# A change to a kernel

A Trainium2 kernel in raw Bass. Each change is traced through the code before it is run; then its result is given, and at the end why.

## The inputs

From the reference program:

~~~python
D_MODEL = 1024
BATCH = 1
SEQ = 256
DEPTH = 2
HEAD_DIM = 64
D_MIX = D_MODEL
SSM_WIDTH = D_MIX // 4
SSM_CH = 16
SSM_GROUPS = SSM_WIDTH // SSM_CH
SSM_STATE = 64
ATTN_HEADS = (D_MIX - SSM_WIDTH) // (2 * HEAD_DIM)
MLA_HEADS = ATTN_HEADS
MLA_NOPE = HEAD_DIM
MLA_ROPE = HEAD_DIM // 2
MLA_V = HEAD_DIM
MLA_Q_RANK = 192
MLA_KV_RANK = 128
NSA_HEADS = ATTN_HEADS
NSA_KV_HEADS = 2
NSA_REP = NSA_HEADS // NSA_KV_HEADS
NSA_DIM = HEAD_DIM
CMP_BLOCK = 32
CMP_STRIDE = 16
SEL_BLOCK = 64
SEL_TOPN = 8
WINDOW = 256
REL_BUCKETS = 32
REL_MAX_DIST = 128
XATTN_HEADS = 4
XATTN_DIM = D_MODEL // XATTN_HEADS
MEM_TOKENS = 256
FF_DENSE = 2816
N_EXPERTS = 8
TOP_K = 2
FF_EXPERT = 3584
Q_BLOCK = 128
ROPE_THETA = 10000.0
EPS = 1e-6
NEG_INF = -1e30
FORCE = 1e9
N_DENSE = (DEPTH + 1) // 2
N_MOE = DEPTH // 2
MLA_WIDTH = MLA_HEADS * MLA_V
NSA_WIDTH = NSA_HEADS * NSA_DIM
IN_COLS = sum(IN_SPLITS)
kernel_name = "hymba_s5_mla_nsa_moe_trunk"
~~~

The reference program's inputs, by name, type and shape:

~~~text
x: float32 [1, 256, 1024]
mem: float32 [1, 256, 1024]
w_in: float32 [2, 1024, 1778]
w_out: float32 [2, 1024, 1024]
mix_norm: float32 [2, 1024]
out_norm: float32 [2, 1024]
ssm_a_re: float32 [2, 16, 64]
ssm_a_im: float32 [2, 16, 64]
ssm_b_re: float32 [2, 16, 64, 16]
ssm_b_im: float32 [2, 16, 64, 16]
ssm_c_re: float32 [2, 16, 16, 64]
ssm_c_im: float32 [2, 16, 16, 64]
ssm_d: float32 [2, 256]
ssm_log_dt: float32 [2, 16]
ssm_w_glu: float32 [2, 256, 256]
mla_q_norm: float32 [2, 192]
mla_w_uq: float32 [2, 192, 576]
mla_kv_norm: float32 [2, 128]
mla_w_ukv: float32 [2, 128, 768]
nsa_cmp_pe: float32 [2, 2, 32, 64]
nsa_cmp_w1: float32 [2, 2, 2048, 64]
nsa_cmp_w2: float32 [2, 2, 64, 64]
rel_bias: float32 [32, 6]
xattn_norm: float32 [2, 1024]
mem_norm: float32 [2, 1024]
xattn_wq: float32 [2, 1024, 1024]
xattn_wkv: float32 [2, 1024, 2048]
xattn_wo: float32 [2, 1024, 1024]
ffn_norm: float32 [2, 1024]
dense_w_gate: float32 [1, 1024, 2816]
dense_w_up: float32 [1, 1024, 2816]
dense_w_down: float32 [1, 2816, 1024]
moe_router: float32 [1, 1024, 8]
moe_w_gate: float32 [1, 8, 1024, 3584]
moe_w_up: float32 [1, 8, 1024, 3584]
moe_w_down: float32 [1, 8, 3584, 1024]
final_norm: float32 [1024]
~~~

## The kernel

This version passes the check below. Parts that the changes do not touch are left out, as marked.

~~~python
import math
from contextlib import ExitStack
import concourse.bass as bass
from concourse import mybir
import numpy as np
ALU = mybir.AluOpType
ACT = mybir.ActivationFunctionType
AX = mybir.AxisListType
F32 = mybir.dt.float32
F32R = mybir.dt.float32r
U32 = mybir.dt.uint32
I32 = mybir.dt.int32
P = 128
D = 1024
KD = D // P
T = 256
TT = T // P
L = 2
NH = 6
HD = 64
NOPE, ROPE = 64, 32
QK = NOPE + ROPE
NCMP = 15
CSTRIDE = 16
NPAIR = 16
XH = 4
FD, FE = 2816, 3584
NE = 8
PIECE = 256
DENSE_PIECES, MOE_PIECES = FD // PIECE, FE // PIECE
# ... lines 31 to 84 left out
PAIR_ORDER = (0, 3, 1, 4, 2, 5)
# ... lines 86 to 142 left out
class ExpertPass:
    def __init__(self, sems, turn):
        self.sems, self.turn = sems, turn
# ... lines 146 to 149 left out
def trunk(nc, x, mem, weights, lparams, consts, onehot, relb, fgain, out, scratch, biasline, routed, expert_out, mem_cols):
    with ExitStack() as ctx:
# ... lines 152 to 155 left out
        def over(name, shape, of, at=0):
# ... lines 157 to 162 left out
        row = sb("row", [P, TT, D])
# ... lines 164 to 171 left out
        ckvT = sb("ckvT", [P, T])
        qT = attn[0:QK, 0:NH * T].rearrange("p (h n) -> p h n", h=NH)
        kT = attn[0:QK, NH * T:2 * NH * T].rearrange("p (h n) -> p h n", h=NH)
        vm = sb("vm", [P, TT, 384])
        uT = sb("uT", [P, 2, T])
        qz = attn[:, 2 * NH * T:3 * NH * T].rearrange("p (h n) -> p h n", h=NH)
# ... lines 178 to 180 left out
        kc = attn[:, 3 * NH * T:4 * NH * T].rearrange("p (a b n) -> p a b n", a=2, b=3)
# ... lines 182 to 186 left out
        rt = sb("rt", [P, 2, 96])
        kcT = sb("kcT", [P, 16])
# ... lines 189 to 191 left out
        hidr = sb("hidr", [HD, 96])
# ... lines 193 to 216 left out
        def lpv(name):
            a, w = LP[name]
            return lp[:, a:a + w]
# ... lines 220 to 222 left out
        sin2 = cs("rope")[:, 32:64].rearrange("p (t c) -> p t c", t=2)
        half = cs("half")
        cols = lpv("cols")
# ... lines 226 to 232 stand in the diff
        rowf = row[:, :, :].rearrange("p t n -> p (t n)")
        z = rowf[:, 0:704].rearrange("p (t n) -> p t n", t=2)
        krp = rowf[:, 704:896].rearrange("p (t n) -> p t n", t=2)
        qrow = rowf[:, 896:2048].rearrange("p (t h n) -> p t h n", t=2, h=NH)
        prob = kc[:, :, :, :].rearrange("p a b n -> p (a b n)")[:, 0:1536].rearrange("p (b n) -> p b n", b=4)
        ftab = [[big[:, 0], big[:, 1]], [col, big[:, 1]]]
        columns = [colr, bigr]
        bigf = big[:, :, :, :].rearrange("p a b n -> p (a b n)")
        state = [g[:, 0], g[:, 1]] + [lpv("uq")[:, i * 512:(i + 1) * 512].rearrange("p (c n) -> p c n", c=2) for i in range(2)]
# ... lines 242 to 251 left out
        w1f = lpv("w1")
# ... lines 253 to 255 left out
        kcf = kc[:, :, :, :].rearrange("p a b n -> p (a b n)")
# ... lines 257 to 265 left out
        sums = small[:, 92:132]
# ... lines 267 to 361 left out
        def bank(name):
            if name in COLUMN_BANKS:
                return banks[COLUMN_BANKS[name]]
            return banks[(index(name) - len(COLUMN_BANKS)) % ROT]
# ... lines 366 to 394 left out
        def layer_chunk_upper(act, l, c):
# ... lines 396 to 401 left out
            act.activation(upper_slot(c), ring[:, c % RING, :], ACT.Copy).then_inc(wt_upper[l], 1)
# ... lines 403 to 409 left out
        def upper_part(act, land, first, c, turns, used, base, done):
# ... lines 411 to 414 left out
            act.activation(upper[:, third(q), :], ring[:, q % RING, :], ACT.Copy).then_inc(done, 1)
# ... lines 416 to 419 left out
        def dense_pe(pe, last_rows, last_columns):
            f0 = COMMON
            def part(i, half, n):
# ... lines 423 to 426 left out
                for t in range(TT):
# ... lines 428 to 431 left out
                    for k in range(4):
                        x = slice(t * P, (t + 1) * P)
# ... lines 434 to 440 left out
            def turn(i, n):
                pe.wait_ge(hid_done, TT * n + TT)
                for f in range(2):
                    for t in range(TT):
# ... lines 445 to 456 stand in the diff
                            w = slice(f * 1024 + nn * 512, f * 1024 + (nn + 1) * 512)
# ... lines 458 to 478 stand in the diff
                pe.wait_ge(hT_done, n + 1)
                up, lo = upper[:, third(q), :], lower[:, q % RING, :]
                for nn in range(2):
                    for t in range(TT):
                        for f in range(2):
                            x = slice(f * T + t * P, f * T + (t + 1) * P)
                            w = slice(f * 1024 + nn * 512, f * 1024 + (nn + 1) * 512)
# ... lines 486 to 500 left out
        before = cs("before")
# ... lines 502 to 531 left out
        N = MOE_PIECES
        def moe_pe(pe, m, used, first):
# ... lines 534 to 536 left out
            def part(i, half, buf, count):
                up, lo = operands(3 * i - 1 + half, count)
                for k in range(4):
                    w = slice(k * 512, (k + 1) * 512)
                    kk = 4 * half + k
                    ins = split_product(pe, banks[i % 2][:, :], xeu[buf][:, kk, :], xel[buf][:, kk, :], up[:, w], lo[:, w],
                                        half == 0 and k == 0, half == 1 and k == 3)
                ins.then_inc(used, 1)
            def turn(i, g):
                pe.wait_ge(m["hid"], m.at("hid", g + 1))
# ... lines 547 to 556 stand in the diff
                        ins = split_product(pe, banks[3 + nn][:, :], htu[:, i % 2, x], htl[:, i % 2, x], up[:, w], lo[:, w],
                                            start and f == 0, stop and f == 1)
                ins.then_inc(used, 1)
# ... lines 560 to 569 left out
            def turn_rows(e, buf, loads):
                pe.wait_ge(m[f"rows{buf}"], m.at(f"rows{buf}", 16 * loads))
                pe.wait_ge(m["xe"], m.at("xe", e))
                for k in range(KD):
                    ins = pe.transpose(banks[5 + k // 4][:, (k % 4) * P:(k % 4 + 1) * P], xr[:, buf, k * P:(k + 1) * P], ident)
# ... lines 575 to 580 left out
            def scatter_last():
                pe.wait_ge(m["y"], m.at("y", NE + 1))
                pe.wait_ge(m["oh"], m.at("oh", 1))
                for t in range(TT):
                    for nn in range(2):
# ... lines 586 to 599 stand in the diff
                with pe.Fori(1, N // 2 - 1) as r:
                    step(0, e, 2 * r, buf, buf)
                    step(1, e, 2 * r + 1, buf, buf)
                if loads is not None:
# ... lines 604 to 615 stand in the diff
                if half == 0:
                    pe.wait_ge(m["xe_half"], m.at("xe_half", 1))
                else:
# ... lines 619 to 621 left out
                for k in range(4):
                    w = slice(k * 512, (k + 1) * 512)
# ... lines 624 to 627 left out
            with pe.Fori(0, NE // 2 - 1) as pair:
# ... lines 629 to 634 left out
        def dense_act(act, first_features, last_features, next_steps, next_trigonometry):
            def up(c, r=0):
                first = c < 3 and isinstance(r, int)
                if first and c == 0:
                    wait_tile(act, 0, "xp3")
                upper_part(act, landed, COMMON, c, r, weights_used,
                           (None if c == 0 else RING + COMMON) if first else RING + COMMON + c - 2 + 6 * r, upper_done)
# ... lines 642 to 653 left out
            def copy_units(i, n):
# ... lines 655 to 657 left out
                act.activation(htu[:, i % 2, :], banks[7][:, :], ACT.Copy).then_inc(units_upper, 1)
            def step(i, n, r=0, chunks=3):
                copy_units(i, n)
                up(3 * i + 5, r)
                silu(i + 1, n + 1)
                for c in range(1, chunks):
                    up(3 * i + 5 + c, r)
# ... lines 665 to 685 left out
        def moe_act(act, m, used, base, land, first, features):
            def up(c, e, r=0):
                free = base + MOE_CHUNKS * e + c - 2 + 6 * r
                upper_part(act, land, first, c, e * (MOE_CHUNKS // RING) + r, used,
                           (None if c == 0 else base) if isinstance(e, int) and isinstance(r, int) and e == 0 and c < 3 else free,
                           m["upper"])
# ... lines 692 to 694 left out
            def copy_units(i, g):
                act.wait_ge(m["htr"], m.at("htr", g + 1))
                act.activation(htu[:, i % 2, 0:256], banks[2][:, 0:256], ACT.Copy).then_inc(m["ht_up"], 1)
            def copy_onehot():
                act.wait_ge(m["oh_t"], m.at("oh_t", 1))
                act.activation(ohT, banks[7][:, 0:256], ACT.Copy).then_inc(m["oh"], 1)
# ... lines 701 to 709 left out
            def expert_rows(e, chunks):
                act.wait_ge(used, base + chunks)
                act.wait_ge(m["ye_free"], m.at("ye_free", e + 1))
                for nn in range(2):
                    ins = act.activation(ye[:, nn * 512:(nn + 1) * 512], banks[3 + nn][:, :], ACT.Copy)
                ins.then_inc(m["y"], 1)
            def step(i, e, n, r=0, c=None, chunks=3):
                c = 3 * i + 5 if c is None else c
                g = N * e + n
                copy_units(i, g)
                up(c, e, r)
                silu(i + 1, g + 1)
                for j in range(1, chunks):
                    up(c + j, e, r)
            def expert(e, buf, more=True):
                step(0, e, 0)
                step(1, e, 1)
                with act.Fori(1, N // 2 - 1) as r:
                    step(0, e, 2 * r, r)
                    step(1, e, 2 * r + 1, r)
                if more:
                    gathered(e + 1, 1 - buf)
                    step(0, e, N - 2, c=3 * (N - 2) + 5)
                    step(1, e, N - 1, c=3 * (N - 1) + 5)
                    expert_rows(e, MOE_CHUNKS * e + 3 * N + 2)
                else:
                    copy_onehot()
                    step(0, e, N - 2, c=3 * (N - 2) + 5, chunks=1)
                    copy_units(1, N * e + N - 1)
# ... lines 739 to 743 left out
                act.wait_ge(used, base)
            up(0, 0)
            up(1, 0)
# ... lines 747 to 754 stand in the diff
                expert(2 * pair + 1, 1)
            expert(NE - 2, 0)
            expert(NE - 1, 1, more=False)
        def dense_dve(dve, last_half, next_angles, next_factors):
            def low(c, n=0):
                lower_part(dve, COMMON, c, upper_done, c + 1 + n, split_done)
# ... lines 761 to 770 left out
            def step(i, n, r=0, chunks=3):
                units(i, n)
                low(3 * i + 5, 6 * r)
                product(i + 1, n + 1)
                for c in range(1, chunks):
                    low(3 * i + 5 + c, 6 * r)
            low(0)
            last_half(low)
            low(2)
            product(0, 0)
            low(3)
            low(4)
            step(0, 0)
            step(1, 1)
            e = (DENSE_PIECES - 1) // 2 - 2
            with dve.Fori(1, e) as r:
# ... lines 787 to 796 left out
            for n in range(2):
                for t in range(TT):
# ... lines 799 to 803 left out
                    dve.tensor_tensor(hs, hs, banks[2 * t + n][:, :], ALU.add).then_inc(ffn_added, 1)
        def router_on_dve(dve):
# ... lines 806 to 814 left out
            def choose():
# ... lines 816 to 827 left out
                dve.tensor_tensor(sel, comb, oh1, ALU.add).then_inc(route, 1)
# ... lines 829 to 848 left out
        def moe_dve(dve, m, tile, first, choose, differences, shares):
# ... lines 850 to 863 left out
            def low(c, e, n=0):
                lower_part(dve, first, c, m["upper"], m.at("upper", MOE_CHUNKS * e + c + 1 + n), m["split"])
# ... lines 866 to 872 left out
            def step(i, e, n, r=0, c=None, chunks=3):
                c = 3 * i + 5 if c is None else c
                g = N * e + n
                units(i, g)
                low(c, e, 6 * r)
                product(i + 1, g + 1)
                for j in range(1, chunks):
                    low(c + j, e, 6 * r)
            def merge(j):
# ... lines 882 to 886 left out
                dve.scalar_tensor_tensor(h[:, t, :], fetched[:, 2 * t + c, :], w, h[:, t, :], ALU.mult, ALU.add).then_inc(m["merged"], 1)
            def expert(e, buf):
                step(0, e, 0)
                step(1, e, 1)
                with dve.Fori(1, N // 2 - 1) as r:
                    step(0, e, 2 * r, r)
                    step(1, e, 2 * r + 1, r)
                gathered(e + 1, 1 - buf)
                step(0, e, N - 2, c=3 * (N - 2) + 5)
                step(1, e, N - 1, c=3 * (N - 1) + 5)
            def expert_last(e):
                step(0, e, 0)
                step(1, e, 1)
                with dve.Fori(1, N // 2 - 3) as r:
                    step(0, e, 2 * r, r)
                    step(1, e, 2 * r + 1, r)
                for n in range(N - 6, N - 2):
                    step(n % 2, e, n, c=3 * n + 5)
                    merge(n - (N - 6))
                step(0, e, N - 2, c=3 * (N - 2) + 5, chunks=1)
                units(1, N * e + N - 1)
            def add_last():
                dve.wait_ge(m["merged"], m.at("merged", 4))
                for t in range(TT):
                    for nn in range(2):
# ... lines 912 to 914 left out
                        dve.scalar_tensor_tensor(hs, banks[(5, 6, 7, 2)[q]][:, :], comb[:, t, NE - 1:NE], hs,
                                                 ALU.mult, ALU.add).then_inc(m["added"], 1)
            low(0, 0)
            choose()
            onehot_first()
            differences()
            low(1, 0)
# ... lines 922 to 929 stand in the diff
                expert(2 * pair + 1, 1)
            expert(NE - 2, 0)
# ... lines 932 to 934 left out
        def moe_pool(pool, m, tile):
# ... lines 936 to 949 left out
            link(pool.tensor_scalar(base8, iota8, float(P), -float(P) * tile, ALU.mult, ALU.add))
            link(pool.tensor_tensor(slot8, rank, base8.unsqueeze(1).broadcast_to([P, TT, 8]), ALU.add))
            def pick(to, values):
# ... lines 953 to 955 left out
                for w in (4, 2, 1):
                    link(pool.tensor_tensor(picked[:, :, :, 0:w], picked[:, :, :, 0:w], picked[:, :, :, w:2 * w], ALU.add))
# ... lines 958 to 962 left out
            link(pool.tensor_tensor(pos4, pos4, src4, ALU.add))
# ... lines 964 to 987 left out
            for j in range(4):
                pool.indirect_dma_start(fetched[:, j, :], None, expert_out[:, :],
                                        bass.IndirectOffsetOnAxis(ap=from_slot[:, j:j + 1], axis=0)).then_inc(m["fetched"], 16)
# ... lines 991 to 1031 left out
        def _(pe):
            mm = pe.matmul
# ... lines 1034 to 1108 left out
            for l in range(L):
                xh = columns[l]
                if l == 0:
# ... lines 1112 to 1114 left out
                    mm(banks[3][0:NH, 0:384], pt[0:33, 1, 0:NH], pt[0:33, 0, 0:384], start=True, stop=True).then_inc(p_pe, 1)
# ... lines 1116 to 1140 left out
                def state_inputs(j):
                    name = f"bu{j}"
                    wait_free(pe, l, name)
                    for c in range(2):
                        ins = mm(bank(name)[:, c * T:(c + 1) * T], bt[:, j, c, :], uT[:, j // 4, :], start=True, stop=True)
                    finish(name, ins)
                def state_outputs(j):
                    pe.wait_ge(state_ready[l], j + 1)
                    y = yb[32 * (j % 4):32 * (j % 4) + 32, (j // 4) * T:(j // 4 + 1) * T]
                    mm(y, cp[:, 0, j, :], state[j % 4][:, 0, :], start=True, stop=False)
                    mm(y, cp[:, 1, j, :], state[j % 4][:, 1, :], start=False, stop=True).then_inc(g_free[l], 1)
# ... lines 1152 to 1159 left out
                wait_free(pe, l, "ckvT")
                b = bank("ckvT")
# ... lines 1162 to 1164 left out
                finish("ckvT", ins)
# ... lines 1166 to 1169 left out
                finish("kwT", ins)
                wait_drained(pe, l, "ck")
                wait_drained(pe, l, "cv")
# ... lines 1173 to 1182 stand in the diff
                for t in range(TT):
                    for name, a, n in ((f"qn{t}", 0, 384), (f"qr{t}", 384, 192)):
                        wait_free(pe, l, name)
                        for k in range(2):
                            ins = mm(bank(name)[:, 0:n], ql[:, k, t * P:(t + 1) * P], uq[:, k, a:a + n],
                                     start=(k == 0), stop=(k == 1))
                        finish(name, ins)
                state_inputs(1)
# ... lines 1191 to 1199 stand in the diff
                    ins = mm(bank(f"vm{t}")[:, 0:384], ckvT[:, t * P:(t + 1) * P], ukv[:, 384:768], start=True, stop=True)
                    finish(f"vm{t}", ins)
                pe.wait_ge(hid_ready[l], 1)
                wait_free(pe, l, "kcv")
                b = bank("kcv")
                mm(b[0:64, 0:16], w2[0:HD, 0, :], hid[:, 0, 0:16], start=True, stop=True)
                mm(b[64:128, 0:16], w2[0:HD, 0, :], hid[:, 0, 16:32], start=True, stop=True)
                ins = mm(b[0:96, 16:80], hidr[:, :], w2[0:HD, 1, :], start=True, stop=True)
# ... lines 1208 to 1213 left out
                for i in range(3):
                    wait_free(pe, l, f"qT{i}")
                    for hh in range(2):
                        for t in range(TT):
                            c = (hh * TT + t) * P
                            ins = pe.transpose(bank(f"qT{i}")[0:QK, c:c + P], qrow[:, t, 2 * i + hh, :], ident)
                    finish(f"qT{i}", ins)
# ... lines 1221 to 1229 stand in the diff
                wait_free(pe, l, "pcT")
                for t in range(TT):
                    ins = pe.transpose(bank("pcT")[0:96, t * P:(t + 1) * P], pc[:, t, :, :].rearrange("p h n -> p (h n)"), ident)
                finish("pcT", ins)
                wait_drained(pe, l, "pcT")
                for t in range(TT):
                    wait_free(pe, l, f"oc{t}")
                    ins = mm(bank(f"oc{t}")[:, 0:384], pcs[:, t * P:(t + 1) * P], vbd[:, :], start=True, stop=True)
                    finish(f"oc{t}", ins)
                def scores(*heads):
# ... lines 1240 to 1243 left out
                    for i in heads:
                        wait_free(pe, l, f"s{i}")
                        hh = head_of(i) % NH
                        if i < NH:
                            q, k = qT[:, hh, :], kT[:, hh, :]
                        else:
                            x = slice(64 * (hh // 3), 64 * (hh // 3) + 64)
                            q, k = qz[x, hh, :], (kslT if i < 2 * NH else kwnT)[x, :]
                        parts.append((f"s{i}", q, k))
                    for name, q, k in parts:
                        mm(bank(name)[:, 0:128], q[:, 0:128], k[:, 0:128], start=True, stop=True)
                    for name, q, k in parts:
                        finish(name, mm(bank(name)[:, 128:384], q[:, 128:256], k, start=True, stop=True))
                def outputs(i):
                    hh, gi = head_of(i) % NH, kv_group(head_of(i))
# ... lines 1259 to 1261 left out
                    if i < NH:
                        v = [vm[:, t, hh * 64:(hh + 1) * 64] for t in range(TT)]
# ... lines 1264 to 1269 left out
                    mm(ob[1][:, hh * 64:(hh + 1) * 64], p[:, 256:384], v[1], start=False, stop=True).then_inc(pe_note[l], 1)
# ... lines 1271 to 1402 left out
        def _(act):
# ... lines 1404 to 1409 left out
            def drained(ins):
                ins.then_inc(act_drained[l], 1)
# ... lines 1412 to 1426 left out
            def memory_scale():
                act.wait_ge(p_pool, 1)
                for t in range(TT):
                    A(memrows[:, t, :], memrows[:, t, :], ACT.Copy, scale=rstd[:, 6 + t:7 + t]).then_inc(p_act, 1)
            def memory_drain(i):
                act.wait_ge(p_pe, 1 + (2 if i == 0 else 4))
                A(memraw[:, 2 * i:2 * i + 2, :], banks[5 + i % 3][:, :], ACT.Copy).then_inc(p_act, 1)
# ... lines 1434 to 1442 left out
            for l in range(L):
                xh = columns[l]
                if l:
                    act.wait_ge(hid_done, TT * DENSE_PIECES)
                    act.wait_ge(ftab_ready[l], 1)
                    A(bigf[:, 2048:4096], rowf, ACT.Copy).then_inc(ftab_ready[l], 1)
# ... lines 1449 to 1467 left out
                drained(ins)
# ... lines 1469 to 1475 left out
                drained(ins)
# ... lines 1477 to 1486 left out
                for t in range(TT):
                    A(z[:, t, 0:192], z[:, t, 0:192], ACT.Copy, scale=rstd[:, 2 + t:3 + t])
                A(z[:, 0, 192:320], z[:, 0, 192:320], ACT.Copy, scale=rstd[:, 4:5])
                A(z[:, 1, 192:320], z[:, 1, 192:320], ACT.Copy, scale=rstd[:, 5:6]).then_inc(z_ready[l], 1)
# ... lines 1491 to 1495 left out
                for k in range(KD):
                    A(xh[:, k, :], memraw[:, k, :], ACT.Copy, scale=cols[:, C_MEM + k:C_MEM + k + 1]).then_inc(mem_upper[l], 1)
                wait_tile(act, l, "cqT")
                A(ql[:, 0, :], bank("cqT")[:, 0:256], ACT.Copy, scale=cols[:, C_QN:C_QN + 1])
                drained(A(ql[0:64, 1, :], bank("cqT")[0:64, 256:512], ACT.Copy, scale=cols[0:64, C_QN + 1:C_QN + 2]))
                wait_tile(act, l, "ckvT")
                A(ckvT[:, :], bank("ckvT")[:, 0:256], ACT.Copy, scale=cols[:, C_KVN:C_KVN + 1])
                act.wait_ge(ftab_ready[l], l + 1)
                drained(A(kT[64:96, :, :], bank("ckvT")[64:96, 256:512].unsqueeze(1).broadcast_to([32, NH, T]), ACT.Copy))
                wait_tile(act, l, "kwT")
                drained(A(kwnT[:, :], bank("kwT")[:, 0:256], ACT.Copy))
                wait_drained(act, l, "hid")
                link(A(hid[:, :, :], hid[:, :, :], ACT.Gelu_apprx_tanh))
                A(hidr[:, :].rearrange("p (g r n) -> p g r n", g=2, r=3),
                  hid[:, 1, :].rearrange("p (g n) -> p g n", g=2).unsqueeze(2).broadcast_to([HD, 2, 3, 16]),
                  ACT.Copy).then_inc(hid_ready[l], 1)
                for t in range(TT):
                    wait_tile(act, l, f"qn{t}")
# ... lines 1514 to 1520 stand in the diff
                    wait_tile(act, l, f"vm{t}")
                    drained(A(vm[:, t, :], bank(f"vm{t}")[:, 0:384], ACT.Copy))
                for i in range(3):
                    wait_tile(act, l, f"qT{i}")
                    drained(A(qT[:, 2 * i:2 * i + 2, :], bank(f"qT{i}")[0:QK, :].rearrange("p (h n) -> p h n", h=2), ACT.Copy))
# ... lines 1526 to 1528 left out
                drained(A(pcs[:, :], bank("pcT")[0:96, 0:256], ACT.Copy))
# ... lines 1530 to 1539 left out
                for i in range(HEADS):
                    if i in MEMK:
# ... lines 1542 to 1548 left out
                        drained(A(xk[:, 2 * m:2 * m + 2, :], bank(f"mk{m}")[:, :], ACT.Copy))
# ... lines 1550 to 1552 left out
                    drained(A(pt[:, i % 2, 0:384], bank(f"pT{i}")[:, 0:384], ACT.Copy))
# ... lines 1554 to 1556 left out
                def memory_values(m, t):
                    wait_tile(act, l, f"mv{m}_{t}")
                    drained(A(xv[:, t, m * 512:(m + 1) * 512], bank(f"mv{m}_{t}")[:, :], ACT.Copy))
                wait_tile(act, l, "gl")
                drained(A(pt[:, 0, :], bank("gl")[:, :], ACT.Tanh, scale=0.5))
# ... lines 1562 to 1581 left out
                def softmax(i):
# ... lines 1583 to 1588 left out
                    drained(ins)
                for i in range(XH):
                    wait_tile(act, l, f"xq{i}")
                    drained(A(xq[:, 2 * i:2 * i + 2, :], bank(f"xq{i}")[:, :], ACT.Copy))
# ... lines 1593 to 1598 left out
                for i in range(XH):
                    wait_tile(act, l, f"xo{i}")
                    A(xor[:, 2 * i:2 * i + 2, :], bank(f"xo{i}")[:, :], ACT.Copy).then_inc(tr_upper[l], 1)
# ... lines 1602 to 1610 left out
                def rows_and_weights():
                    act.wait_ge(rstd_ready[l], 5)
                    for t in range(TT):
                        A(row[:, t, :], h[:, t, :], ACT.Copy, scale=rstd[:, t:t + 1]).then_inc(row_ready[l], 1)
# ... lines 1615 to 1629 left out
            for t in range(TT):
                A(row[:, t, :], h[:, t, :], ACT.Copy, scale=rstd[:, t:t + 1]).then_inc(f_act, 1)
        @block.vector
        def _(dve):
# ... lines 1634 to 1638 left out
            def drained(ins):
                ins.then_inc(dve_drained[l], 1)
# ... lines 1641 to 1648 left out
            def transposes_lower(stage, to, gain, n, tiles=range(4), up=colr):
                for i in tiles:
# ... lines 1651 to 1656 left out
                    drained(ins)
# ... lines 1658 to 1663 left out
            def angles(l):
# ... lines 1665 to 1679 left out
                dve.tensor_scalar(ab, ab, 1.0, math.pi / 2, ALU.mult, ALU.add).then_inc(par_ready[l], 1)
# ... lines 1681 to 1700 left out
            for l in range(L):
# ... lines 1702 to 1728 left out
                drained(tt(uT[:, :, :], bank("u")[:, :].rearrange("p (c n) -> p c n", c=2),
# ... lines 1730 to 1747 left out
                link(dve.tensor_scalar(gates, gates, 1.0, 0.5, ALU.add, ALU.mult))
                dve.memset(krp[:, :, 0:64], 0.0)
                def rotate(out, x1, x2, c, s, shape):
                    n = shape[1]
                    a, b = (rt[:, i, 0:n * 16].rearrange("p (h n) -> p h n", h=n) for i in range(2))
                    tt(a, x1, c, ALU.mult)
                    link(tt(b, x2, s, ALU.mult))
                    link(tt(out[0], a, b, ALU.subtract))
                    tt(a, x2, c, ALU.mult)
                    link(tt(b, x1, s, ALU.mult))
# ... lines 1758 to 1765 stand in the diff
                tt(qz[0:64, 0:2, :], b[0:64], r[0:64], ALU.mult)
                drained(tt(qz[64:128, 3:5, :], b[64:128], r[64:128], ALU.mult))
                layer_chunk_lower(dve, l, 6)
# ... lines 1769 to 1771 left out
                tt(qz[0:64, 2, :], bank("q1")[0:64, 0:256], rows_bc[0:64, :], ALU.mult)
                tt(qz[64:128, 5, :], bank("q1")[64:128, 0:256], rows_bc[64:128, :], ALU.mult)
                drained(tt(kslT[:, :], bank("q1")[:, 256:512], rows_bc[:, :], ALU.mult))
                for v, name in enumerate(("ck", "cv")):
                    wait_tile(dve, l, name)
                    for gi in range(2):
                        x = slice(gi * 64, (gi + 1) * 64)
                        b = bank(name)[x, 0:T]
                        tt(kc[0:64, v, gi, :], b, rows_bc[x, :], ALU.mult)
                        ins = tt(kc[64:128, v, gi, 0:255], b[:, 1:256], rows_bc[x, 1:256], ALU.mult)
                    drained(ins)
# ... lines 1783 to 1795 left out
                drained(ins)
                def states(j):
# ... lines 1798 to 1806 left out
                    drained(tt(tmpd[:, 2:4, :], b, f1, ALU.mult))
                    settled(f"bu{j}")
                    tt(gg[:, 0, :], tmpd[:, 0, :], tmpd[:, 3, :], ALU.add)
                    link(tt(gg[:, 1, :], tmpd[:, 1, :], tmpd[:, 2, :], ALU.subtract))
                    for c in range(2):
                        ins = dve.tensor_tensor_scan(gg[:, c, :], mag[:, j:j + 1].broadcast_to([P, T]), gg[:, c, :], 0.0,
                                                     ALU.mult, ALU.add)
# ... lines 1814 to 1816 left out
                    dve.wait_ge(mem_upper[l], k + 1)
                    dve.scalar_tensor_tensor(memr[:, k, :], memraw[:, k, :], cols[:, C_MEM + k:C_MEM + k + 1],
                                             f32(xh[:, k, :]), ALU.mult, ALU.subtract).then_inc(mem_split[l], 1)
# ... lines 1820 to 1831 stand in the diff
                    settled(("hid", "qr0")[t])
                    wait_tile(dve, l, f"qr{t}")
                    b = bank(f"qr{t}")[:, 0:192].rearrange("p (h n) -> p h n", h=NH)
                    c, s = (x[:, t, :].unsqueeze(1).broadcast_to([P, NH, 16]) for x in (cos2, sin2))
                    drained(rotate((qrow[:, t, :, 64:80], qrow[:, t, :, 80:96]), b[:, :, 0:16], b[:, :, 16:32], c, s, [P, NH, 16]))
# ... lines 1837 to 1839 left out
                dve.tensor_copy(kcT[:, :], b[:, 0:16])
                drained(tt(vbd[:, :].rearrange("p (h n) -> p h n", h=NH), b[0:96, 16:80].unsqueeze(1).broadcast_to([96, NH, 64]),
# ... lines 1842 to 1844 left out
                wait_tile(dve, l, "sc")
                b = bank("sc")[:, 0:192].rearrange("p (t h n) -> p t h n", t=2, h=NH)
                tt(xc[:, 0, :, 0:7], b[:, 0, :, 0:7], btab[:, :, 159:256:CSTRIDE], ALU.add)
                ins = tt(xc[:, 1, :, 0:NCMP], b[:, 1, :, 0:NCMP], btab[:, :, 31:256:CSTRIDE], ALU.add)
                drained(ins)
                settled("sc")
# ... lines 1851 to 1856 left out
                link(dve.tensor_reduce(csum3, pc[:, :, :, 0:NCMP], AX.X, ALU.add))
# ... lines 1858 to 1861 left out
                for t in range(TT):
                    wait_tile(dve, l, f"oc{t}")
                    drained(tt(row[:, t, 640:1024].rearrange("p (h n) -> p h n", h=NH),
                               bank(f"oc{t}")[:, 0:384].rearrange("p (h n) -> p h n", h=NH),
                               csum3[:, t, :].unsqueeze(2).broadcast_to([P, NH, 64]), ALU.mult))
                def masked_scores(i):
# ... lines 1868 to 1873 left out
                    sc = -float(QK) ** -0.5 if i < NH else -float(HD) ** -0.5
                    dve.tensor_tensor_reduce(p[:, 0:128], b[:, 0:128], m[:, 128:256], sc, 3.0e38, ALU.add, ALU.min,
                                             mx[:, a:a + 1])
                    drained(dve.tensor_tensor_reduce(p[:, 128:384], b[:, 128:384], m, sc, 3.0e38, ALU.add, ALU.min,
# ... lines 1878 to 1901 left out
                for i in range(HEADS):
# ... lines 1903 to 1908 left out
                    if i == HEADS - LEAD - 1:
                        dve.wait_ge(g_free[l], 8)
                        for c in range(2):
                            dve.scalar_tensor_tensor(uT[:, c, :], uT[:, c, :], cols[:, C_D + c:C_D + c + 1], yb[:, c * T:(c + 1) * T],
                                                     ALU.mult, ALU.add).then_inc(ys_pre[l], 1)
# ... lines 1914 to 1920 left out
                drained(dve.scalar_tensor_tensor(y3, pt[:, 0, :].rearrange("p (t n) -> p t n", t=2), 1.0, bank("yr")[:, :].rearrange("p (t n) -> p t n", t=2),
# ... lines 1922 to 1937 left out
                def add_half(stage, n, t):
                    wait_tile(dve, l, f"{stage}{n}_{t}")
                    hs = h[:, t, n * 512:(n + 1) * 512]
                    drained(tt(hs, hs, bank(f"{stage}{n}_{t}")[:, :], ALU.add))
# ... lines 1942 to 1982 left out
                def probabilities_drain(i):
# ... lines 1984 to 1986 left out
                    drained(dve.tensor_copy(pt[:, i % 2, :], bank(f"xp{i}")[:, :]))
# ... lines 1988 to 1998 left out
                for i in range(XH):
# ... lines 2000 to 2004 left out
                    drained(dve.tensor_tensor(colr[:, 2 * i:2 * i + 2, :].rearrange("p k n -> p (k n)"), bank(f"xo{i}")[:, :],
# ... lines 2006 to 2012 left out
                def feature_columns(tiles):
# ... lines 2014 to 2016 left out
                    for i in tiles:
# ... lines 2018 to 2022 left out
                        drained(ins)
# ... lines 2024 to 2151 left out
def constants():
    c = np.zeros((P, CSW), np.float32)
    def put(name, a):
        at, w = CS[name]
        c[:a.shape[0], at:at + w] = a
# ... lines 2157 to 2181 left out
    one = np.zeros((33, 512), np.float32)
    one[np.where(dist >= 0, bucket, 32), np.arange(384)] = 1.0
    return c, one
def blocks(w):
    return w.reshape(-1, P, w.shape[-1]).transpose(1, 0, 2)
def pack_weights(a):
    out = np.zeros((CHUNKS, P, SLOT), np.float32)
    c = 0
    def put(x):
        nonlocal c
        x = x.reshape(P, -1)
        out[c, :, :x.shape[1]] = x
        c += 1
# ... lines 2195 to 2198 left out
    def ffn(experts, pieces):
# ... lines 2200 to 2205 left out
        def down(e, i):
            put(blocks(experts[e][2][i * PIECE:(i + 1) * PIECE]))
        flat = [(e, i) for e in range(len(experts)) for i in range(pieces)]
        gu(*flat[0])
        for now, after in zip(flat, flat[1:]):
# ... lines 2211 to 2213 left out
    for l in range(L):
# ... lines 2215 to 2231 left out
        for i in range(XH):
            put(blocks(wkv[:, i * 256:(i + 1) * 256]))
# ... lines 2234 to 2237 left out
        for i in range(XH):
            put(blocks(a["xattn_wq"][l][:, i * 256:(i + 1) * 256]))
        for n in range(2):
            put_pair(a["xattn_wo"][l], n)
        if l % 2 == 0:
            ffn([(a["dense_w_gate"][l // 2], a["dense_w_up"][l // 2], a["dense_w_down"][l // 2])], DENSE_PIECES)
# ... lines 2244 to 2248 left out
def pack_layer(a, l):
    out = np.zeros((P, LPW), np.float32)
    def put(name, x, off=0):
        at, w = LP[name]
        x = x.reshape(x.shape[0], -1)
        out[:x.shape[0], at + off:at + off + x.shape[1]] = x
# ... lines 2255 to 2257 left out
    for at, name in ((C_MIX, "mix_norm"), (C_OUT, "out_norm"), (C_XN, "xattn_norm"), (C_MEM, "mem_norm"), (C_FFN, "ffn_norm"),
                     (C_ARE, "ssm_a_re"), (C_AIM, "ssm_a_im"), (C_D, "ssm_d"), (C_KVN, "mla_kv_norm")):
        x = column(a[name][l])
        out[:, c + at:c + at + x.shape[1]] = x
    out[:, c + C_LDT:c + C_LDT + 8] = column(np.repeat(a["ssm_log_dt"][l], 64))
    qn = a["mla_q_norm"][l]
    out[:, c + C_QN] = qn[:P]
# ... lines 2265 to 2272 stand in the diff
    put("uq", uq[:P])
    put("uq", uq[P:], 576)
    ukv = a["mla_w_ukv"][l].reshape(P, NH, 2, 64)
    put("ukv", ukv[:, :, 0].reshape(P, -1))
    put("ukv", ukv[:, :, 1].reshape(P, -1), 384)
    bt = np.zeros((P, 8, 2, P), np.float32)
    ct = np.zeros((P, 2, 8, 32), np.float32)
# ... lines 2280 to 2286 left out
    put("bt", bt)
    put("ct", ct)
    return out
def kernel(**inputs):
    import concourse.bacc as bacc
    from concourse.bass_utils import run_bass_kernel_spmd
    a = {k: np.asarray(v) for k, v in inputs.items()}
    cst, onehot = constants()
    at, w = CS["router"]
    cst[:, at:at + w] = blocks(a["moe_router"][0]).reshape(P, w)
    relb = np.concatenate([a["rel_bias"], np.full((1, NH), NEG / 8, np.float32)], axis=0)
    arrays = {
        "x": np.ascontiguousarray(a["x"][0]), "mem": np.ascontiguousarray(a["mem"][0]),
        "weights": pack_weights(a), "lparams": np.stack([pack_layer(a, l) for l in range(L)]),
# ... lines 2301 to 2313 left out
~~~

## The check

Each version is built for the chip and then run in the instruction-level simulator with its race detector on. The run must end, and the outputs must be finite and agree with the reference within bounds. A version can fail by a data race, a semaphore race, a deadlock, NaN or inf, wrong values, a read of memory that it has not written, or a refusal by the build. The simulator fills memory that was never written with NaN and refuses most reads of bytes that still belong to an earlier tile. The race detector takes semaphore waits and drains, with what follows from them, as order. Queue order serves between TensorE's matmuls and transposes, except in the row-tile case below; on another engine it does not order a compute instruction's write after an earlier compute instruction's read, whatever the distance. It also counts as data races, when nothing orders them, two engines on one PSUM bank and 32-partition quadrant, reads included; two matmuls from different row tiles of one tiling mode into one bank and quadrant; and two Pool instructions in which different Q7 cores both read or both write the same 16 partitions, the cores being counted from each operand's start partition. A wait on an engine's compute instruction covers its earlier compute instructions. Most reads of SBUF or PSUM bytes last written under another tensor's name are refused, padding included.

## Change 1, to the kernel above

~~~diff
--- before.py
+++ after.py
@@ -226,7 +226,7 @@
         glu = lpv("glu").rearrange("p (k n) -> p k n", k=2)
         uq = lpv("uq").rearrange("p (k n) -> p k n", k=2)
         ukv = lpv("ukv")
-        w1 = lpv("w1").rearrange("p (v m n) -> p v m n", v=2, m=NPAIR)
+        w1 = lpv("w1").rearrange("p (m n) -> p m n", m=NPAIR)
         w2 = lpv("w2").rearrange("p (v n) -> p v n", v=2)
         bt = lpv("bt").rearrange("p (j c n) -> p j c n", j=8, c=2)
         ct = lpv("ct").rearrange("p (c j n) -> p c j n", c=2, j=8)
@@ -445,12 +445,14 @@
                         c = f * T + t * P
                         ins = pe.transpose(banks[7][:, c:c + P], hr[:, i % 2, t, f * P:(f + 1) * P], ident)
                 ins.then_inc(hT_tr, 1)
-            def down(i, n, start=False):
+            def down(i, n, start=False, between=None):
                 q = f0 + 3 * i + 4
                 pe.wait_ge(split_done, 3 * n + 5)
                 pe.wait_ge(hT_done, n + 1)
                 up, lo = upper[:, third(q), :], lower[:, q % RING, :]
                 for f in range(2):
+                    if f == 1 and between:
+                        between()
                     for t in range(TT):
                         x = slice(f * T + t * P, f * T + (t + 1) * P)
                         for nn in range(2):
@@ -458,21 +460,22 @@
                             ins = split_product(pe, banks[2 * t + nn][:, :], htu[:, i % 2, x], htl[:, i % 2, x],
                                                 up[:, w], lo[:, w], start and f == 0, False)
                 ins.then_inc(weights_used, 1)
-            def step(i, n, start=False):
+            def step(i, n, start=False, between=None):
                 part(i + 1, 0, n + 1)
                 turn(i, n)
                 part(i + 1, 1, n + 1)
-                down(i, n, start)
+                down(i, n, start, between=between)
             part(0, 0, None)
             last_columns()
             part(0, 1, None)
             step(0, 0, True)
             step(1, 1)
-            with pe.Fori(1, (DENSE_PIECES - 1) // 2) as r:
+            with pe.Fori(1, (DENSE_PIECES - 1) // 2 - 1) as r:
                 step(0, 2 * r)
                 step(1, 2 * r + 1)
             n = DENSE_PIECES - 1
-            turn(n, n)
+            step(n - 2, n - 2)
+            step(n - 1, n - 1, between=lambda: turn(n, n))
             def last_down():
                 q = f0 + 3 * n + 2
                 pe.wait_ge(split_done, 3 * n + 3)
@@ -547,10 +550,12 @@
                 for f in range(2):
                     ins = pe.transpose(banks[2][:, f * P:(f + 1) * P], hr[:, i % 2, 0, f * P:(f + 1) * P], ident)
                 ins.then_inc(m["htr"], 1)
-            def down(i, g, start=False, stop=False, final=False):
+            def down(i, g, start=False, stop=False, final=False, between=None):
                 up, lo = operands(3 * i + 2 if final else 3 * i + 4, 3 * g + (3 if final else 5))
                 pe.wait_ge(m["ht"], m.at("ht", g + 1))
                 for f in range(2):
+                    if f == 1 and between:
+                        between()
                     x = slice(f * P, (f + 1) * P)
                     for nn in range(2):
                         w = slice(f * 1024 + nn * 512, f * 1024 + (nn + 1) * 512)
@@ -586,14 +591,14 @@
                         q = 2 * t + nn
                         pe.matmul(banks[(5, 6, 7, 2)[q]][:, :], ohT[:, t * P:(t + 1) * P], ye[:, nn * 512:(nn + 1) * 512],
                                   start=True, stop=True).then_inc(m["scat"], 1)
-            def step(i, e, n, buf, after, start=False, stop=False):
+            def step(i, e, n, buf, after, start=False, stop=False, between=None):
                 g = N * e + n
                 part(i + 1, 0, after, 3 * g + 3)
                 turn(i, g)
                 part(i + 1, 1, after, 3 * g + 4)
                 if start:
                     pe.wait_ge(m["y"], m.at("y", e + 1))
-                down(i, g, start, stop)
+                down(i, g, start, stop, between=between)
             def expert(e, buf, loads=None):
                 step(0, e, 0, buf, buf, start=True)
                 step(1, e, 1, buf, buf)
@@ -604,12 +609,12 @@
                     turn_rows(e + 1, 1 - buf, loads)
                 else:
                     turn_onehot()
-                step(0, e, N - 2, buf, buf)
                 if loads is not None:
+                    step(0, e, N - 2, buf, buf)
                     pe.wait_ge(m["xe"], m.at("xe", e + 2))
                     step(1, e, N - 1, buf, 1 - buf, stop=True)
                 else:
-                    turn(1, N * e + N - 1)
+                    step(0, e, N - 2, buf, buf, between=lambda: turn(1, N * e + N - 1))
                     down(1, N * e + N - 1, stop=True, final=True)
             gather_first()
             for half in range(2):
@@ -747,8 +752,8 @@
             features()
             up(2, 0)
             gathered(0, 0)
+            up(3, 0)
             silu(0, 0)
-            up(3, 0)
             up(4, 0)
             with act.Fori(0, NE // 2 - 1) as pair:
                 expert(2 * pair, 0)
@@ -922,8 +927,8 @@
             shares()
             gathered(0, 0)
             low(2, 0)
+            low(3, 0)
             product(0, 0)
-            low(3, 0)
             low(4, 0)
             with dve.Fori(0, NE // 2 - 1) as pair:
                 expert(2 * pair, 0)
@@ -1173,10 +1178,8 @@
                 pe.wait_ge(lp_landed, 16)
                 wait_free(pe, l, "hid")
                 b = bank("hid")
-                for v in range(2):
-                    for m in range(NPAIR):
-                        ins = mm(b[0:HD, v * 45:(v + 1) * 45], w1[:, v, m, :], kc[:, v, :, 2 * m:2 * m + 225:CSTRIDE],
-                                 start=(m == 0), stop=(m == NPAIR - 1))
+                for m in range(NPAIR):
+                    ins = mm(b[:, 0:90], w1[:, m, :], kc[:, :, :, 2 * m:2 * m + 225:CSTRIDE], start=(m == 0), stop=(m == NPAIR - 1))
                 finish("hid", ins)
                 state_inputs(0)
                 wait_drained(pe, l, "cqT")
@@ -1191,9 +1194,7 @@
                 wait_drained(pe, l, "ckvT")
                 for i in range(3):
                     wait_free(pe, l, f"kn{i}")
-                    for hh in range(2):
-                        c = (2 * i + hh) * 64
-                        ins = mm(bank(f"kn{i}")[0:HD, hh * T:(hh + 1) * T], ukv[:, c:c + 64], ckvT[:, :], start=True, stop=True)
+                    ins = mm(bank(f"kn{i}")[:, 0:T], ukv[:, i * P:(i + 1) * P], ckvT[:, :], start=True, stop=True)
                     finish(f"kn{i}", ins)
                 for t in range(TT):
                     wait_free(pe, l, f"vm{t}")
@@ -1221,9 +1222,9 @@
                 wait_drained(pe, l, "kcv")
                 wait_free(pe, l, "sc")
                 for t in range(TT):
-                    for hh in range(NH):
-                        c = (t * NH + hh) * 16
-                        ins = mm(bank("sc")[:, c:c + 16], qz[:, hh, t * P:(t + 1) * P], kcT[:, :], start=True, stop=True)
+                    for hh in PAIR_ORDER:
+                        c, x = (t * NH + hh) * 16, slice(64 * (hh // 3), 64 * (hh // 3) + 64)
+                        ins = mm(bank("sc")[:, c:c + 16], qz[x, hh, t * P:(t + 1) * P], kcT[x, :], start=True, stop=True)
                 finish("sc", ins)
                 state_outputs(1)
                 pe.wait_ge(cexp_ready[l], 1)
@@ -1514,7 +1515,9 @@
                     drained(A(qrow[:, t, :, 0:64], bank(f"qn{t}")[:, 0:384].rearrange("p (h n) -> p h n", h=NH), ACT.Copy))
                 for i in range(3):
                     wait_tile(act, l, f"kn{i}")
-                    drained(A(kT[0:64, 2 * i:2 * i + 2, :], bank(f"kn{i}")[0:64, :].rearrange("p (h n) -> p h n", h=2), ACT.Copy))
+                    for hh in range(2):
+                        ins = A(kT[0:64, 2 * i + hh, :], bank(f"kn{i}")[64 * hh:64 * hh + 64, 0:T], ACT.Copy)
+                    drained(ins)
                 if l == 0:
                     act.wait_ge(s_scr, 16)
                 for t in range(TT):
@@ -1758,8 +1761,6 @@
                     return tt(out[1], a, b, ALU.add)
                 link(dve.memset(kc[:, :, 2, :], 0.0))
                 dve.tensor_copy(kc[:, :, 2, 0:32:2], cols[:, C_PE:C_PE + 32].rearrange("p (v m) -> p v m", v=2))
-                dve.memset(qz[64:128, 0:3, :], 0.0)
-                dve.memset(qz[0:64, 3:6, :], 0.0)
                 wait_tile(dve, l, "q0")
                 b = bank("q0")[:, :].rearrange("p (m n) -> p m n", m=2)
                 r = rows_bc[:, :].unsqueeze(1).broadcast_to([P, 2, T])
@@ -1820,12 +1821,14 @@
                 wait_tile(dve, l, "hid")
                 b = bank("hid")
                 for v in range(2):
-                    ins = dve.tensor_copy(rt[0:64, 0, v:v + 1], b[0:64, v * 45 + 30:v * 45 + 31])
+                    x = slice(64 * v, 64 * v + 64)
+                    ins = dve.tensor_copy(rt[x, 0, 0:1], b[x, v * 45 + 30:v * 45 + 31])
                 link(ins)
                 for v in range(2):
+                    x = slice(64 * v, 64 * v + 64)
                     ins = dve.tensor_scalar(hid[:, v, :].rearrange("p (g n) -> p g n", g=2)[:, :, 0:NCMP],
-                                            b[0:64, v * 45:v * 45 + 30].rearrange("p (g n) -> p g n", g=2),
-                                            rt[0:64, 0, v:v + 1], None, ALU.add)
+                                            b[x, v * 45:v * 45 + 30].rearrange("p (g n) -> p g n", g=2),
+                                            rt[x, 0, 0:1], None, ALU.add)
                 drained(ins)
                 states(0)
                 for t in range(TT):
@@ -2265,8 +2268,8 @@
     out[:64, c + C_QN + 1] = qn[P:]
     for v in range(2):
         out[:, c + C_PE + v * NPAIR:c + C_PE + (v + 1) * NPAIR] = column(a["nsa_cmp_pe"][l, v])
-        put("w1", blocks(a["nsa_cmp_w1"][l, v]), v * NPAIR * 64)
         put("w2", a["nsa_cmp_w2"][l, v], v * 64)
+    put("w1", np.stack([blocks(a["nsa_cmp_w1"][l, v]) for v in range(2)], axis=2))
     put("glu", blocks(a["ssm_w_glu"][l]))
     uq = a["mla_w_uq"][l].reshape(192, NH, QK)
     uq = np.concatenate([uq[:, :, :NOPE].reshape(192, -1), uq[:, :, NOPE:].reshape(192, -1)], axis=1)
~~~

### Trace

1. The hunks in diff order:
- `w1` view becomes [P, 16, 128] in place of [P, 2, 16, 64].
- Dense `down` and `step` gain `between`. The PE `Fori` bound drops by one, with steps `n - 2` and `n - 1` unrolled and `turn(n, n)` moved inside the last `down`. Bank 7, `hid_done`, `hT_done` and `hT_tr` are involved.
- MoE `down` and `step` gain `between`. The last expert puts `turn(1, ...)` inside `down(0, ...)`. Bank 2, `m["hid"]` and `m["ht"]` are involved.
- ACT swaps `silu(0, 0)` with `up(3, 0)`, and DVE swaps `product(0, 0)` with `low(3, 0)`.
- `hid`: 16 matmuls of 128 output rows by 90 columns replace 32 of 64 by 45.
- `kn{i}`: one matmul with M=128 replaces two with M=64.
- `sc`: K goes from 128 to 64, in `PAIR_ORDER`, into bank "sc".
- ACT drains `kn` in two copies.
- Two `qz` memsets are removed.
- The DVE drain of `hid` uses partitions 64:128 for v=1.
- Host packing of `w1` changes.

2. `w1` layout. `blocks(...)` gives [128, 16, 64] for each v, and stacking on axis 2 gives [128, 16, 2, 64]. Flattened, that is 2048 columns, the same total as before. `w1[:, m, :]` is therefore columns (v, n), 128 wide. Host and view agree.

3. Dense pieces: 2816 // 256 = 11. The old loop ran r=1..4, covering steps 2..9. The new loop runs r=1..3, covering steps 2..7, and then `step(8, 8)` and `step(9, 9, ...)`. Parity of i is kept. In the loop form each r advances 6 chunks. Is the ring index kept when i is 8 rather than 0? `third(q)` and `q % RING` must be unchanged by a multiple of 6. `f"r"` bookkeeping on ACT advances `6 * r`, and `MOE_CHUNKS // RING` per expert is added to r, so a ring turn is 6 chunks. `last_down` already uses absolute n. The definitions of `RING` and `third` are left out.

4. Can `turn(10, 10)` inside `down(9)` deadlock? It waits `hid_done` >= 22. That product needs part 10, and both halves of it are issued before `down(9)`. ACT's `up(32)` comes before `silu(10)`. With three upper slots it needs chunk 29 released, and chunk 29 is `part(10, 0)`, which is earlier on PE. DVE's `low(32)` follows `upper_done`. None of these needs the end of `down(9)`, which is chunk 31. No cycle.

5. Does `turn(10)` overwrite bank 7 while units 9 are still being read? `down(9)` has already passed `pe.wait_ge(hT_done, n + 1)` before its f loop, the same wait that preceded the old `turn`. The next `htu` slot is 10 % 2 = 0, while `down(9)` reads slot 1. The reader of slot 0, `down(8)`, completes earlier in the PE matmul stream. It holds.

6. MoE, last expert, N=14. `step(0, e, 12, between=...)` issues both halves of part 13 before `down`, and `down` waits `m["ht"]` first. `turn(1, ...)` then waits `m["hid"]` for piece 13. ACT runs `copy_units(0)`, `up(41)`, `silu(1)`. Chunk 41 reuses the slot of 38, which is `part(13, 0)`, already issued. DVE mirrors that and then runs `units(1, ...)`. Bank 2 has been drained through `ht`. Closed.

7. The swap at the first expert. `up(3, 0)` has free = base + 3 - 2 = base + 1. That is the release of chunk 0 by the first half on PE, which depends on `xe_half` rather than on `silu`. DVE's `low(3, 0)` waits for upper count 4, and ACT now supplies it before `silu`. `product(0, 0)` comes after it on DVE and still finds `silu`. No cycle in the printed lines.

8. `hid` matmul. The moving operand `kc[:, :, :, 2*m:2*m+225:CSTRIDE]` is 2 x 3 x 15 = 90 columns, and its last element is 30 + 224 = 254. Column 254 of the upper half is written by the `0:255` write. Output rows 0..63 with columns 0..44 are v=0, and rows 64..127 with columns 45..89 are v=1. The off-diagonal blocks are unused. Both "ck" and "cv" are awaited first. The stationary operand is 128 x 128, so this is a full-array accumulation group in one bank.

9. DVE drain of `hid`. For v=1, x is 64:128. The copy reads `b[64:128, 75:76]` and writes `rt[64:128, 0, 0:1]`. `link(ins)` then orders both scalars before the `tensor_scalar` instructions. The tensor input and pointer scalar share start partition 64, and the output starts at 0. The tensor input is in PSUM, so there is no pair of SBUF tensor inputs in different quadrants. The next rotate follows `settled("hid")`. Sound.

10. `kn`. `ukv[:, i*128:(i+1)*128]` is heads 2i and 2i+1, 64 columns each. Output rows 0:64 and 64:128 are copied to `kT[0:64, 2*i + hh, :]`. `drained` fires once per i, as before, on the second copy, which also covers the first. Counts are unchanged.

11. Removed `qz` memsets. Does a printed reader still touch the cleared halves? Heads 0..2 are written in rows 0:64 and heads 3..5 in rows 64:128. `scores` slices `qz[x, hh, :]`, and the new `sc` slices with x as well. Every printed read hits written bytes. `kcT[x]` has both halves, from the two `kcv` matmuls into rows 0:64 and 64:128.

12. `sc` in PE terms. The new lines are `for hh in PAIR_ORDER:` with `x = slice(64 * (hh // 3), ...)` and `mm(bank("sc")[:, c:c + 16], qz[x, hh, ...], kcT[x, :], ...)`. With `PAIR_ORDER = (0, 3, 1, 4, 2, 5)` at t=0:
- hh=0: operand rows 0:64, output columns 0:16, output partitions 0:128.
- hh=3: operand rows 64:128, output columns 48:64, output partitions 0:128.
- hh=1: rows 0:64, columns 16:32.
- hh=4: rows 64:128, columns 64:80.

The pattern repeats at t=1, from column 96. K=64 starting at row 0 and K=64 starting at row 64 are two row tiles of one tiling mode.

13. Is there anything between hh=0 and hh=3? No wait stands inside the loop. The only order is the PE queue, and `finish("sc", ins)` comes after all twelve. All outputs go to one bank and all four quadrants. The Trainium skill's PSUM page says different row tiles may not access one bank at once, that software must synchronise them, and that two TensorE writes from different row tiles of one tiling mode into one bank and quadrant raise `PSUM_COLLISION`. Disjoint columns do not help, since the guard is by bank and quadrant. The check counts exactly this as a data race, and queue order does not serve across these row tiles.

14. Contrast with `scores`, which also uses 64-row slices but gives each head its own `bank(name)`. The old `sc` used all 128 rows with zeroed halves, so it had one row tile. The new values would be right arithmetically; only the concurrency is at fault.

15. Ranking. The `sc` matmuls conflict on every schedule, first in layer 0, at the pair hh=0 and hh=3. The earlier changed places (`hid`, `kn`) close, and the dense and MoE loops come later and also close. The forecast is a data race on the "sc" bank between row tiles.

Verdict before the run: it fails with a data race (chance of passing: 4 in 100).

### Result

The version failed with a data race.

~~~text
PsumBankConflict: PSUM bank conflict (core 0): PE WRITE(bank3) and the earlier PE WRITE(bank3) both use PSUM bank 3, partitions 0-31, and nothing orders them: the earlier instruction is PE instruction #434 and engine PE is only synchronized with PE instructions through #417. PSUM collision: two Tensor Engine matmuls from different row tiles (stationary operands at SBUF partitions 0 and 64, tiling mode 64x128) write the same PSUM bank quadrant (partitions 0-127 and 0-127) without ordering. The PE array runs different row tiles of one tiling mode concurrently; on trn2 this is NRT error 1004 (PSUM_COLLISION) at 4 or more fp32 columns per matmul and silently wrong sums at 1-2 columns.
Prior Instruction I-746 :  PE Matmult wait:S[dve_drained_0]>=16 out=[dt.float32@bank3_set:[[512, 128], [1, 16]]] in=[dt.float32@kcT_set:[[16, 64], [1, 16]], dt.float32@attn_set+3072:[[6144, 64], [1, 128]]] start_tensor_calc=True stop_tensor_calc=True tile_size=(64, 128) tile_position=(0, 0) 
Current Instruction I-747 :  PE Matmult out=[dt.float32@bank3_set+48:[[512, 128], [1, 16]]] in=[dt.float32@kcT_set+1024:[[16, 64], [1, 16]], dt.float32@attn_set+397056:[[6144, 64], [1, 128]]] start_tensor_calc=True stop_tensor_calc=True tile_size=(64, 128) tile_position=(64, 0) 
~~~

## Trying a fix

Steps 12 and 13 found this fault: I-746 is head 0 at t=0 (SBUF partition 0, output column 0) and I-747 is head 3 (partition 64, column 48). Both write bank3 over partitions 0-127, and PE is synchronized only through #417, before #434.

~~~diff
--- before.py
+++ after.py
@@ -191,4 +191,5 @@
         hid = sb("hid", [HD, 2, 32])
         hidr = sb("hidr", [HD, 96])
+        sc_rows = ctx.enter_context(nc.semaphore())
         vbd = sb("vbd", [96, 384])
         xc = sb("xc", [P, TT, NH, 16])
@@ -1222,8 +1223,14 @@
                 wait_drained(pe, l, "kcv")
                 wait_free(pe, l, "sc")
-                for t in range(TT):
-                    for hh in PAIR_ORDER:
-                        c, x = (t * NH + hh) * 16, slice(64 * (hh // 3), 64 * (hh // 3) + 64)
-                        ins = mm(bank("sc")[:, c:c + 16], qz[x, hh, t * P:(t + 1) * P], kcT[x, :], start=True, stop=True)
+                for gi in range(2):
+                    x = slice(64 * gi, 64 * gi + 64)
+                    if gi == 1:
+                        pe.wait_ge(sc_rows, l + 1)
+                    for t in range(TT):
+                        for hh in range(3 * gi, 3 * gi + 3):
+                            c = (t * NH + hh) * 16
+                            ins = mm(bank("sc")[:, c:c + 16], qz[x, hh, t * P:(t + 1) * P], kcT[x, :], start=True, stop=True)
+                    if gi == 0:
+                        ins.then_inc(sc_rows, 1)
                 finish("sc", ins)
                 state_outputs(1)
~~~

Heads 0 to 2 finish in row tile 0 before the wait on sc_rows lets heads 3 to 5 start in row tile 64. The count is 1 in layer 0 and 2 in layer 1, and only earlier PE work raises it. The 64-row operands and removed memsets stay. Risks are the form of the semaphore allocation, the semaphore total and a later fault that this stop hid, chiefly in the dense or MoE reordering. Chance of passing: 77 in 100.

The patched version passed the check.

The run confirms that the wait on `sc_rows` orders the two row tiles in "sc"; the patched version was not run on a chip. This cures the fault and keeps the 64-row operands and the removed memsets. It gives up the interleaving of `PAIR_ORDER` and, with it, any overlap of the two row tiles. A bank for each row tile would keep that overlap. The printed `scores` lines name a bank for each head.

## Why change 1 failed

The rule stands in the check's text and in the Trainium skill's PSUM page: two matmuls from different row tiles of one tiling mode must not write one bank and quadrant unordered. Before the change, full 128-row operands left only one row tile, and the zeros in `qz` cancelled the other group's rows of `kcT`. A chip would be harmed: the page measured error 1004 at four or more fp32 columns per matmul, and these write 16.

The trace in hindsight. Steps 12 and 13 decided it.

The chunk numbers of step 4 hold, counted from `f0`. By `q = f0 + 3 * i + 4`, `down(9)` uses chunk 31. `part(10, 0)` uses chunk 3 * 10 - 1 = 29, by the numbering that the MoE `part` prints. Its "None of these" also depends on the left-out `silu` and `third`.

Step 3 rested on left-out `RING` and `third`; steps 4 to 7 rested partly on left-out waits. The patched version keeps those loops, so the simulator accepts them.

To carry over. When matmuls of one tiling mode take their operands from different row tiles, here 64 rows at partitions 0 and 64, check that those from different row tiles write different banks or quadrants, or are ordered by more than the PE queue.
